# A change to a kernel

A Trainium2 kernel in Tile for eight cores. Each change is traced through the code before it is run; then its result is given, and at the end why.

## The inputs

From the reference program:

~~~python
D_MODEL = 1024
BATCH = 1
SEQ = 1024
DEPTH = 2
GRID_W = 64
CTX_LEN = 256
Q_BLOCK = 128
ROPE_THETA = 10000.0
EPS = 1e-6
N_EVEN = (DEPTH + 1) // 2
N_ODD = DEPTH // 2
A_HEADS = 8
A_Q_LORA = 256
A_KV_LORA = 128
A_NOPE = 64
A_ROPE = 32
A_QK = A_NOPE + A_ROPE
A_V = 64
A_WIDTH = A_HEADS * A_V
B_HEADS = 4
B_D = 64
B_V = 2 * B_D
B_WIDTH = B_HEADS * B_V
E_SIZES = (A_Q_LORA, A_KV_LORA, A_ROPE, A_WIDTH,
           2 * B_HEADS * B_D, 2 * B_HEADS * B_D, B_WIDTH, B_WIDTH)
E_IN = sum(E_SIZES)
E_MIX = A_WIDTH + B_WIDTH
C_HEADS = 8
C_KV_HEADS = 2
C_HD = 128
C_WIDTH = C_HEADS * C_HD
O_SIZES = (C_WIDTH, C_KV_HEADS * C_HD, C_KV_HEADS * C_HD, C_WIDTH)
O_IN = sum(O_SIZES)
kernel_name = 'hybrid_mla_diff_gqa_prefix_trunk'
_drawn_inputs = setup_float32
def setup_float32(seed: int = 0) -> dict:
    key = jax.random.key(0)
    ks = iter(jax.random.split(key, 40))
    def nrm(shape, scale):
        return jax.random.normal(next(ks), shape, jnp.float32) * scale
    def gain(shape):
        return 1.0 + nrm(shape, 0.05)
    D = D_MODEL
    NE, NO = N_EVEN, N_ODD
    inputs = {}
    inputs['x'] = nrm((BATCH, SEQ, D), 1.0)
    inputs['c'] = nrm((BATCH, D), 1.0)
    inputs['ctx'] = nrm((BATCH, CTX_LEN, D), 1.0)
    inputs['c_ctx'] = nrm((D,), 1.0)
    inputs['e_norm_g'] = gain((NE, D))
    inputs['e_w_mod'] = nrm((NE, D, 3 * D), 0.5 * D ** -0.5)
    inputs['e_b_mod'] = nrm((NE, 3 * D), 0.02)
    inputs['e_w_in'] = nrm((NE, D, E_IN), D ** -0.5)
    inputs['a_g_cq'] = gain((NE, A_Q_LORA))
    inputs['a_w_uq'] = nrm((NE, A_Q_LORA, A_HEADS * A_QK), A_Q_LORA ** -0.5)
    inputs['a_g_ckv'] = gain((NE, A_KV_LORA))
    inputs['a_w_ukv'] = nrm((NE, A_KV_LORA, A_HEADS * (A_NOPE + A_V)), A_KV_LORA ** -0.5)
    inputs['a_g_qn'] = gain((NE, A_QK))
    inputs['a_g_kn'] = gain((NE, A_QK))
    inputs['b_g_qn'] = gain((NE, B_D))
    inputs['b_g_kn'] = gain((NE, B_D))
    inputs['b_lam_q1'] = nrm((NE, B_D), 0.1)
    inputs['b_lam_k1'] = nrm((NE, B_D), 0.1)
    inputs['b_lam_q2'] = nrm((NE, B_D), 0.1)
    inputs['b_lam_k2'] = nrm((NE, B_D), 0.1)
    inputs['b_g_out'] = gain((NE, B_V))
    inputs['e_w_out'] = nrm((NE, E_MIX, D), E_MIX ** -0.5)
    inputs['o_norm_g'] = gain((NO, D))
    inputs['o_w_mod'] = nrm((NO, D, 3 * D), 0.5 * D ** -0.5)
    inputs['o_b_mod'] = nrm((NO, 3 * D), 0.02)
    inputs['o_w_in'] = nrm((NO, D, O_IN), D ** -0.5)
    inputs['c_g_qn'] = gain((NO, C_HD))
    inputs['c_g_kn'] = gain((NO, C_HD))
    inputs['o_w_out'] = nrm((NO, C_WIDTH, D), C_WIDTH ** -0.5)
    return inputs
def setup_float32(seed=0):
    import zlib
    import numpy as np
    out = dict(_drawn_inputs(seed))
    spreads = {}
    factors = {'ctx': 4.675,
     'e_norm_g': 8.0,
     'e_b_mod': 4.424,
     'a_g_cq': 8.0,
     'a_w_uq': 5.027,
     'a_g_ckv': 8.0,
     'a_g_qn': 8.0,
     'a_g_kn': 8.0,
     'b_g_qn': 8.0,
     'b_g_kn': 8.0,
     'b_lam_q1': 8.0,
     'b_lam_q2': 8.0,
     'b_lam_k2': 8.0,
     'b_g_out': 8.0,
     'o_norm_g': 8.0,
     'o_b_mod': 8.0,
     'c_g_qn': 8.0,
     'c_g_kn': 8.0}
    for name, (base, spread) in spreads.items():
        noise = np.random.default_rng([zlib.crc32(name.encode()), seed]).standard_normal(out[name].shape)
        drawn = base * np.exp(spread * noise) if base else spread * noise
        out[name] = __import__('jax').numpy.asarray(drawn.astype(out[name].dtype))
    for name, factor in factors.items():
        out[name] = (out[name] * factor).astype(out[name].dtype)
    return out
def setup_inputs():
    return {k: jnp.asarray(v).astype(jnp.bfloat16) for k, v in setup_float32(0).items()}
~~~

## The kernel

This version passes the check below. Parts that the changes do not touch are left out, as marked.

~~~python
import math
from contextlib import ExitStack
import numpy as np
from concourse import bass, masks, mybir
F = mybir.dt.float32
FR = mybir.dt.float32r
H = mybir.dt.float16
BF = mybir.dt.bfloat16
ACT = mybir.ActivationFunctionType
OP = mybir.AluOpType
AX = mybir.AxisListType
RG = [list(range(8))]
EPS = 1e-6
GRID_W = 64
LAM_INIT = 0.8 - 0.6 * math.exp(-0.3 * 0)
def input_shard_spec():
    ax = ("core_a", "core_b", "hbm")
    return {
        "x": (None, ax, None),
        "ctx": (None, ax, None),
        "e_w_mod": (None, None, ax),
        "o_w_mod": (None, None, ax),
        "e_b_mod": (None, ax),
        "o_b_mod": (None, ax),
    }
def _angles(dim):
    n = dim // 4
    inv = 10000.0 ** (-np.arange(n, dtype=np.float64) / n)
    t = np.arange(1024)
    return np.concatenate([(t // GRID_W)[:, None] * inv, (t % GRID_W)[:, None] * inv], -1)
def _slot_tables(dim):
    half = dim // 2
    a = np.zeros((128, 10, half))
    a[:, 2:, :] = _angles(dim).reshape(8, 128, half).transpose(1, 0, 2)
    return np.stack([np.cos(a), np.sin(a)], 1).astype(np.float32).reshape(128, -1)
def kernel(tc, ins, outs):
    nc = tc.nc
    out = outs[0]
    v, a, g, te, sy = nc.vector, nc.scalar, nc.gpsimd, nc.tensor, nc.sync
# ... lines 40 to 46 left out
    with tc.sbuf_pool(name="main", bufs=1) as sp, tc.sbuf_pool(name="arena", bufs=1) as ar, tc.sbuf_pool(name="rot", bufs=2) as rot, ExitStack() as stack:
        TAGS = {
            "ones_f": "SC", "dh128": "kc", "dl128": "GN", "dh32": "CC", "dl32": "SC", "gout": "VL", "gsA": "CC", "gsB": "SC", "gsC": "xc", "kTl": "roa", "VC": "chi", "kf": "clo", "hf": "Qc", "sqT": "kTA", "xn": "qTA", "yT": "hhi", "h1": "hlo", "RK": "qTB", "RVL": "kTB",
            "x1T": "CB", "rf": "SB", "csB": "OB", "lamt": "VL", "kcq": "csC", "q1": "RA", "q1s": "RB", "q1f": "rnd", "qT1": "XV", "G1": "GL",
            "ob0": "rnd", "obq0": "Kc", "obq128": "Qc", "ob128": "CA", "y0": "xl", "y128": "xc", "y1": "xl",
            "y1T": "xc", "x1t": "Qc", "gbc": "Kc", "kn": "xv_", "kt_": "SA", "ksq": "ROB", "res": "rob",
            "smrow": "ROB", "wuq": "qTA2", "wukv": "kTA2", "csA": "OA", "RVC": "ROA",
        }
        OFFS = {
            "wgate": 0, "win1g": 32768, "wmod1": 0, "wout1": 0,
            "xsq": 24576, "gtc": 22528,
            "XA": 16384, "xa": 22528, "gt": 28672, "Q2": 16384, "K2": 18944, "rndk": 21504, "wout": 16384,
            "XB": 32768, "xb": 36864, "sqh": 32768, "gt1": 16384,
            "PT0": 6144, "PT1": 49152, "P_0": 49152, "P_1": 51712, "Pt_0": 54272, "Pt_1": 56832,
            "wmod0": 40960, "ln0": 40960, "ln128": 42496, "ct32": 44032, "sqs": 45952,
        }
        def T(shape, dt, name, pool=sp, tag=None):
            key = tag or name
            if key in OFFS:
                return ar.tile(shape, dt, name=name, tag=name, offset=OFFS[key])
            return pool.tile(shape, dt, name=name, tag=TAGS.get(key, key))
        PSP = {}
        PSP["S"] = stack.enter_context(tc.psum_pool(name="Sp", bufs=2, reuse_waits="tile"))
        PSP["T"] = stack.enter_context(tc.psum_pool(name="Tp", bufs=4, reuse_waits="tile"))
        def S_tile():
            return PSP["S"].tile([128, 1024], F, name="S", tag="S")
        def T_tile(dt=F):
            return PSP["T"].tile([128, 512 if dt is F else 1024], dt, name="T", tag="T")
        def after(later, earlier):
            tc.add_manual_dep(
                later.ins,
                earlier.ins.name,
                mybir.DependencyInfo(mybir.DependencyClass.Sync, mybir.DependencyReason.DATA),
                reason="keep the DMA queues free for the exchange",
            )
# ... lines 82 to 85 left out
        def vec_rows(dst, row, key, n, eng=sy):
            src = ins[key]
            src = src[0, :] if len(src.shape) == 2 else src[:]
            eng.dma_start(out=dst[row : row + n, :], in_=src.rearrange("(k p) -> k p", p=128))
        wmod = [T([128, 8, 384], BF, "wmod0"), None]
        bmod = T([1, 768], BF, "bmod")
        vec_rows(vec, 0, "c", 8)
        vec_rows(vec, 8, "c_ctx", 8)
        sy.dma_start(out=wmod[0][:], in_=ins["e_w_mod"][0].rearrange("(k p) c -> p k c", p=128))
        sy.dma_start(out=bmod[:, 0:384], in_=ins["e_b_mod"][:, :])
        xl = T([128, 1024], BF, "xl")
        xc = T([32, 1024], BF, "xc")
        sy.dma_start(out=xl[:], in_=ins["x"][0])
        sy.dma_start(out=xc[:], in_=ins["ctx"][0])
        win = T([128, 8, 1952], BF, "win")
        wgate = T([128, 8, 1024], BF, "wgate")
        winsrc = ins["e_w_in"][0].rearrange("(k p) c -> p k c", p=128)
        sy.dma_start(out=win[:, :, 416:928], in_=winsrc[:, :, 928:1440])
        vec_rows(vecg, 0, "e_norm_g", 8)
        wuq = T([128, 2, 768], BF, "wuq")
# ... lines 106 to 109 left out
        SM = {}
# ... lines 111 to 127 left out
        def rest_of_loads(gate):
            def put(gate_, *pairs):
                for o_, i_ in pairs:
                    after(sy.dma_start(out=o_, in_=i_), gate_)
            put(
                gate,
                (win[:, :, 928:1440], winsrc[:, :, 1440:1952]),
                (csB[:].rearrange("p a b c -> p (a b c)"), tabB[:, :]),
                (csA[:].rearrange("p a b c -> p (a b c)"), tabA[:, :]),
            )
            for key, (o, n) in SM.items():
                small = g.dma_start(out=smrow[:, o : o + n], in_=ins[key][:, :])
            vec_rows(vecg2, 0, "o_norm_g", 8, g)
            vec_rows(vecg2, 8, "a_g_cq", 2, g)
            vec_rows(vecg2, 10, "a_g_ckv", 1, g)
            put(
                small,
                (win[:, :, 0:416], winsrc[:, :, 0:416]),
                (win[:, :, 1440:1952], winsrc[:, :, 1952:2464]),
                (wuq[:], ins["a_w_uq"][0].rearrange("(k p) c -> p k c", p=128)),
                (wukv[:], ins["a_w_ukv"][0]),
                (csC[:].rearrange("p a b -> p (a b)"), tabC[bass.ds(pid * 128, 128), :]),
                (bmod[:, 384:768], ins["o_b_mod"][:, :]),
            )
        def gate_loads(gate):
            after(sy.dma_start(out=wgate[:, :, 0:512], in_=winsrc[:, :, 416:928]), gate)
            after(sy.dma_start(out=wgate[:, :, 512:1024], in_=winsrc[:, :, 2464:2976]), gate)
        idf = T([128, 128], F, "idf")
        masks.make_identity(nc, idf[:])
        idb = T([128, 128], BF, "idb")
        idh = T([128, 128], H, "idh")
        v.tensor_copy(idb[:], idf[:])
        v.tensor_copy(idh[:], idf[:])
        ones = T([128, 128], FR, "ones")
        ones_f = T([128, 128], F, "ones_f")
        v.memset(ones_f[:], 1.0)
        v.tensor_copy(ones[:], ones_f[:])
        onesb = T([1, 128], BF, "onesb")
        v.memset(onesb[:], 1.0)
        sel = T([1, 4], BF, "sel")
        v.memset(sel[:, 0:2], 1.0)
        v.memset(sel[:, 2:4], 0.0)
        epst = T([128, 1], F, "epst")
        v.memset(epst[:], EPS)
        def rsqrt_mean(dst, ss, n):
            p = ss.shape[0]
            a.activation(dst, ss, ACT.Ln, bias=epst[0:p, :], scale=1.0 / n)
            a.activation(dst, dst, ACT.Exp, scale=-0.5)
        def silu_parts(dst, src, tmp):
            a.activation(tmp, src, ACT.Exp, scale=-1.0)
            v.tensor_scalar(tmp, tmp, 1e18, 1.0, OP.min, OP.add)
            a.activation(tmp, tmp, ACT.Ln)
            a.activation(tmp, tmp, ACT.Exp, scale=-1.0)
            v.tensor_tensor(dst, src, tmp, OP.mult)
        startup = stack.enter_context(ExitStack())
        startup.enter_context(tc.manual_schedule())
        vps = T_tile(BF)
        te.transpose(vps[:, 0:16], vec[:], idb[0:16, 0:16])
        vT = T([128, 16], F, "vT")
        v.tensor_copy(vT[:], vps[:, 0:16])
        sil = T([128, 16], F, "sil")
        silt = T([128, 16], F, "silt")
        silu_parts(sil[:], vT[:], silt[:])
        sT = T([128, 2, 2, 8], BF, "sT")
        v.tensor_copy(sT[:, 0].rearrange("p a b -> p (a b)"), sil[:])
        v.tensor_tensor(
            sT[:, 1].rearrange("p a b -> p (a b)"), sil[:], sT[:, 0].rearrange("p a b -> p (a b)"), OP.subtract
        )
        gT = T([128, 19], F, "gT")
        mall = [T([128, 24, 2], F, f"mall{l}") for l in range(2)]
        def modulation(l):
            mps = T_tile()
            for t in range(3):
                o = mps[:, t * 4 : t * 4 + 4]
                for k in range(8):
                    te.matmul(o, wmod[l][:, k, t * 128 : (t + 1) * 128], sT[:, :, :, k], start=(k == 0), stop=False)
                te.matmul(o, bmod[:, l * 384 + t * 128 : l * 384 + (t + 1) * 128], sel[:], start=False, stop=True)
            m4 = T([128, 3, 2, 2], F, f"m4_{l}")
            v.tensor_copy(m4[:].rearrange("p a b c -> p (a b c)"), mps[:, 0:12])
            ml = T([128, 3, 2], F, f"ml{l}")
            v.tensor_tensor(ml[:], m4[:, :, 0, :], m4[:, :, 1, :], OP.add)
            with tc.collective(replica_groups=RG, shared_outs=[mall[l][:]], sems=1) as cc:
                inc = cc.remote_dma_broadcast_einops(
                    mall[l][:].rearrange("p (r t) w -> p r (t w)", r=8),
                    ml[:].rearrange("p t w -> p (t w)"),
                    remote_sem=cc.sems[0],
                    repeat="R p f -> S p R f",
                )
                cc.wait_inc(cc.sems[0], inc, acquire=[mall[l][:]])
            return cc.triggers[-1]
        am = [T([128, 8, 2], F, f"am{l}") for l in range(2)]
        def scale_shift(l):
            gn = gT[:, 8 * l : 8 * l + 8].unsqueeze(2).broadcast_to([128, 8, 2])
            v.scalar_tensor_tensor(am[l][:], mall[l][:, 8:16, :], 1.0, gn, OP.add, OP.mult)
            return am[l]
        rest_of_loads(modulation(0))
        REG = ((0, 0, 128), (1, 128, 160))
        def keep_busy(n):
            for _ in range(n):
                te.matmul(busy[:, 0:384], wmod[0][:, 0, 0:128], wmod[0][:, 1, :], start=True, stop=True)
        busy = T_tile()
        keep_busy(9)
        xsq = T([128, 1024], F, "xsq")
        diags = []
        for src, p in ((xl, 128), (xc, 32)):
            xst = T([128, 1], F, f"xst{p}")
            a.activation(xsq[0:p], src[:], ACT.Square, accum_out=xst[0:p, :])
            rsqrt_mean(xst[0:p, :], xst[0:p, :], 1024)
            dh = T([128, 128], H, f"dh{p}")
            dl = T([128, 128], H, f"dl{p}")
            v.tensor_scalar(dh[0:p, 0:p], idf[0:p, 0:p], xst[0:p, :], None, OP.mult)
            v.scalar_tensor_tensor(dl[0:p, 0:p], idf[0:p, 0:p], xst[0:p, :], dh[0:p, 0:p], OP.mult, OP.subtract)
            diags.append((dh, dl))
        gps = T_tile(BF)
        te.transpose(gps[:, 0:8], vecg[:], idb[0:8, 0:8])
        v.tensor_copy(gT[:, 0:8], gps[:, 0:8])
        hf = T([128, 8, 160], F, "hf")
        hhi = T([128, 8, 160], H, "hhi")
        hlo = T([128, 8, 160], H, "hlo")
        KG = ((0, 3), (3, 3), (6, 2))
        def turned(dst, src, dhl, p, k):
            for i, dg_ in enumerate(dhl):
                te.matmul(dst, src[:, k * 128 : (k + 1) * 128], dg_[0:p, 0:p], start=(i == 0), stop=(i == 1))
        xpl = []
        for k0, n in KG:
            xps = T_tile()
            for k in range(k0, k0 + n):
                turned(xps[:, (k - k0) * 128 : (k - k0 + 1) * 128], xl, diags[0], 128, k)
            xpl.append(xps[:, 0 : n * 128].rearrange("p (k t) -> p k t", k=n))
        xps = T_tile()
        xpc = xps[:, 0:256].rearrange("p (k t) -> p k t", k=8)
        for k in range(8):
            turned(xpc[:, k, :], xc, diags[1], 32, k)
        am0 = scale_shift(0)
        def shifted(src, k0, n, w, t0, t1):
            ks = slice(k0, k0 + n)
            d = hf[:, ks, t0:t1]
            v.tensor_tensor(d, src, am0[:, ks, w : w + 1].broadcast_to([128, n, t1 - t0]), OP.mult)
            v.tensor_tensor(d, d, mall[0][:, ks, w : w + 1].broadcast_to([128, n, t1 - t0]), OP.add)
            a.copy(hhi[:, ks, t0:t1], d)
        def low_part(eng, ks, t0, t1):
            eng.tensor_tensor(hlo[:, ks, t0:t1], hf[:, ks, t0:t1], hhi[:, ks, t0:t1], OP.subtract)
        for (k0, n), src in zip(KG, xpl):
            shifted(src, k0, n, 0, 0, 128)
        for k0, n in KG:
            low_part(v, slice(k0, k0 + n), 0, 128)
        shifted(xpc, 0, 8, 1, 128, 160)
        low_part(v, slice(0, 8), 128, 160)
        sm = T([128, off], F, "sm")
        def SV(key, lo=0, hi=None):
            o, n = SM[key]
            return sm[:, o + lo : o + (n if hi is None else hi)]
        def proj(ps, w, precise, lat=True, tp=None):
            parts = (hhi, hlo) if precise else (hhi,)
            for i, hp in enumerate(parts):
                for k in range(8):
                    lhs = hp[:, k, 0:128] if lat else hp[:, k, 128:160]
                    te.matmul(
                        ps, lhs, w(k), start=(k == 0 and i == 0), stop=(k == 7 and i == len(parts) - 1),
                        tile_position=tp,
                    )
        def W(c0, c1):
            return lambda k: win[:, k, c0:c1]
        XB = T([128, 8, 128], F, "XB")
        XA = T([128, 8, 192], F, "XA")
        XV = T([128, 8, 194], H, "XV")
        xb = T([32, 8, 128], F, "xb")
        xa = T([32, 8, 192], F, "xa")
        xv_ = T([32, 8, 194], H, "xv_")
        for t_ in (XV, xv_):
            v.memset(t_[:, :, 64:65], 1.0)
            v.memset(t_[:, :, 193:194], 1.0)
        RA = T([128, 10, 192], F, "RA")
        RV = T([128, 10, 194], H, "RV")
        def to_heads(lat, cx, dst):
            with tc.collective(replica_groups=RG, shared_outs=[dst[:]], sems=1) as cc:
                i1 = cc.remote_dma_broadcast_einops(
                    dst[:, 2:10, :], lat[:], remote_sem=cc.sems[0], rearrange="R p S f -> S p R f"
                )
                i2 = cc.remote_dma_broadcast_einops(
                    dst[:, 0:2, :],
                    cx[:],
# ... lines 310 to 314 left out
        cl = S_tile()
        proj(cl[:, 0:512], W(416, 928), True)
        a.copy(XB[:, :, 0:64], cl[:, 0:512].rearrange("p (s d) -> p s d", s=8))
        smps = S_tile()
        for o in range(0, off, 512):
            n = min(512, off - o)
            te.matmul(smps[:, o : o + n], onesb[:], smrow[:, o : o + n], start=True, stop=True)
        a.copy(sm[:], smps[:, 0:off])
        proj(cl[:, 512:1024], W(928, 1440), True)
        lamt = T([128, 2, 64], F, "lamt")
        lamd = T([128, 4], F, "lamd")
        v.tensor_tensor(lamt[:, 0, :], SV("b_lam_q1"), SV("b_lam_k1"), OP.mult)
        v.tensor_tensor(lamt[:, 1, :], SV("b_lam_q2"), SV("b_lam_k2"), OP.mult)
        v.reduce_sum(out=lamd[:, 0:2], in_=lamt[:], axis=AX.X)
        a.activation(lamd[:, 0:2], lamd[:, 0:2], ACT.Exp)
        nlam = T([128, 1], F, "nlam")
        v.tensor_tensor(nlam[:], lamd[:, 1:2], lamd[:, 0:1], OP.subtract)
        v.tensor_scalar(nlam[:], nlam[:], -LAM_INIT, None, OP.add)
        def rope_tables(name, cs, nslot, half, keys, lo, eng=v):
            n = len(keys)
            C = T([128, nslot, n, 2 * half], F, "C" + name)
            Sn = T([128, nslot, n, 2 * half], F, "S" + name)
            gs = T([128, n, 2, 2 * half], F, "gs" + name)
            for i, (key, sc) in enumerate(keys):
                for w in range(2):
                    v.tensor_scalar(gs[:, i, w, :], SV(key, lo, lo + 2 * half), sc * (1 - 2 * w), None, OP.mult)
            for i in range(n):
                for hf_ in range(2):
                    d = slice(hf_ * half, (hf_ + 1) * half)
                    e_ = slice((1 - hf_) * half, (2 - hf_) * half)
                    own = gs[:, i, 0, d].unsqueeze(1).broadcast_to([128, nslot, half])
                    oth = gs[:, i, 1 - hf_, e_].unsqueeze(1).broadcast_to([128, nslot, half])
                    eng.tensor_tensor(C[:, :, i, d], cs[0], own, OP.mult)
                    eng.tensor_tensor(Sn[:, :, i, d], cs[1], oth, OP.mult)
            return C, Sn
        gout = T([128, 128], F, "gout")
        v.tensor_scalar(gout[:], SV("b_g_out"), 1.0 - LAM_INIT, None, OP.mult)
        CB, SB = rope_tables(
            "B", (csB[:, 0], csB[:, 1]), 10, 32, (("b_g_qn", 64**-0.5), ("b_g_kn", 1.0)), 0
        )
        GN = T([128, 64], F, "GN")
        v.scalar_tensor_tensor(GN[:], SV("a_g_qn", 0, 64), 96**-0.5, SV("a_g_kn", 0, 64), OP.mult, OP.mult)
        a.copy(XB[:, :, 64:128], cl[:, 512:1024].rearrange("p (s d) -> p s d", s=8))
        c0c = T_tile()
        chunks = ((0, 416, True), (416, 928, True), (928, 1440, True), (1440, 1952, False))
        for i in range(2):
            for k in range(8):
                for j in (1, 2, 0, 3):
                    c0, c1, pr = chunks[j]
                    if i and not pr:
                        continue
                    te.matmul(
                        c0c[32 * j : 32 * j + 32, 0 : c1 - c0], (hhi, hlo)[i][:, k, 128:160], win[:, k, c0:c1],
                        start=(k == 0 and i == 0), stop=(k == 7 and (i == 1 or not pr)),
                        tile_position=(0, 32 * j),
                    )
        a.copy(xb[:, :, 0:64], c0c[32:64, :].rearrange("p (s d) -> p s d", s=8))
        a.copy(xb[:, :, 64:128], c0c[64:96, :].rearrange("p (s d) -> p s d", s=8))
        RB = T([128, 10, 128], F, "RB")
        gate_loads(to_heads(XB, xb, RB))
        CA, SA = rope_tables(
            "A", (csA[:, 0], csA[:, 1]), 10, 16, (("a_g_qn", 96**-0.5), ("a_g_kn", 1.0)), 64, g
        )
        gps2 = T_tile(BF)
        te.transpose(gps2[:, 0:11], vecg2[:], idb[0:11, 0:11])
        v.tensor_copy(gT[:, 8:19], gps2[:, 0:11])
        c0l = T_tile()
        proj(c0l[:, 0:416], W(0, 416), True)
        ct32 = T([128, 3, 160], F, "ct32")
        chi = T([128, 3, 160], H, "chi")
        clo = T([128, 3, 160], H, "clo")
        sqs = T([128, 256], F, "sqs")
        gc = gT[:, 16:19]
        def latents(ps, p, t0, kr):
            st = T([128, 2], F, f"lst{t0}")
            a.activation(sqs[0:p, 0:256], ps[0:p, 0:256], ACT.Square, scale=1.0 / 16.0, accum_out=st[0:p, 0:1])
            a.activation(sqs[0:p, 0:128], ps[0:p, 256:384], ACT.Square, scale=128**-0.5, accum_out=st[0:p, 1:2])
            rs = T([128, 2], F, f"lrs{t0}")
            rsqrt_mean(rs[0:p, :], st[0:p, :], 1)
            ln = T([128, 384], F, f"ln{t0}")
            a.activation(ln[0:p, 0:256], ps[0:p, 0:256], ACT.Copy, scale=rs[0:p, 0:1])
            v.tensor_scalar(ln[0:p, 256:384], ps[0:p, 256:384], rs[0:p, 1:2], None, OP.mult)
            v.tensor_copy(kr[:, :, 160:192], ps[0:p, 384:416].unsqueeze(1).broadcast_to([p, 8, 32]))
            tp = T_tile()
            for k in range(3):
                te.transpose(tp[:, k * p : (k + 1) * p], ln[0:p, k * 128 : (k + 1) * 128], idf[0:p, 0:p])
            tv = tp[:, 0 : 3 * p].rearrange("q (k t) -> q k t", k=3)
            v.tensor_tensor(ct32[:, :, t0 : t0 + p], tv, gc.unsqueeze(2).broadcast_to([128, 3, p]), OP.mult)
            a.copy(chi[:, :, t0 : t0 + p], ct32[:, :, t0 : t0 + p])
            g.tensor_tensor(
                clo[:, :, t0 : t0 + p], ct32[:, :, t0 : t0 + p], chi[:, :, t0 : t0 + p], OP.subtract
            )
        latents(c0c, 32, 128, xa)
        clv = T_tile()
        proj(clv[:], W(1440, 1952), False)
        def sum_squares(R, d, name):
            src = R[:].rearrange("p s (w d) -> p (s w) d", d=d)
            sq = T([128, 20, d], F, "sq" + name, tag="sqh")
            sq_ = a.activation(sq[:], src, ACT.Square)
            ss = T([128, 20], F, "ss" + name)
            return sq, ss, sq_
        def sum_reduce(sq, ss):
            return v.reduce_sum(out=ss[:], in_=sq[:], axis=AX.X)
        def inv_rms(ss, d, name):
            rs = T([128, 20], F, "rs" + name)
            rsqrt_mean(rs[:], ss[:], d)
            return rs[:].rearrange("p (s w) -> p s w", w=2)
        def rope(eng, src, C, Sn, half, tmp, dst):
            eng.tensor_tensor(tmp[:, :, 0:half], src[:, :, half : 2 * half], Sn[:, :, 0:half], OP.mult)
            eng.tensor_tensor(tmp[:, :, half:], src[:, :, 0:half], Sn[:, :, half:], OP.mult)
            eng.tensor_tensor(src, src, C, OP.mult)
            eng.tensor_tensor(dst, src, tmp, OP.add)
        ncopy = [0]
        def transposed(src, dst, ident, dt):
            per = 4 if dt is F else 8
            for s0 in range(0, 10, per):
                n = min(per, 10 - s0)
                tp = T_tile(dt)
                for s in range(n):
                    te.transpose(tp[:, s * 128 : (s + 1) * 128], src[:, s0 + s, :], ident[:])
                ncopy[0] += 1
                (a.copy if ncopy[0] % 2 else v.tensor_copy)(
                    dst[:, s0 * 128 : (s0 + n) * 128], tp[:, 0 : n * 128]
                )
                yield
        rnd = T([128, 10, 96], FR, "rnd")
        rndf = rnd[:].bitcast(F)
        sqB, ssB, _ = sum_squares(RB, 64, "B")
        sum_reduce(sqB, ssB)
        latents(c0l, 128, 0, XA)
        rsB = inv_rms(ssB, 64, "B")
        (v.tensor_copy)(xv_[:, 0:8:2, 65:193], c0c[96:128, :].rearrange("p (s d) -> p s d", s=4))
        a.copy(xv_[:, 1:8:2, 65:193], c0c[96:128, :].rearrange("p (s d) -> p s d", s=4))
        for i in range(2):
            (a.copy if i == 0 else v.tensor_copy)(
                XV[:, i:8:2, 65:193], clv[:].rearrange("p (s d) -> p s d", s=4)
            )
        QB = T([128, 10, 128], F, "QB", tag="Qc")
        KB = T([128, 10, 128], F, "KB", tag="Kc")
        tmpB = T([128, 10, 2, 64], F, "tmpB", tag="sqh")
        v.tensor_tensor(
            RB[:].rearrange("p s (w d) -> p s w d", w=2), RB[:].rearrange("p s (w d) -> p s w d", w=2),
            rsB.unsqueeze(3).broadcast_to([128, 10, 2, 64]), OP.mult,
        )
        for i, (eng, dst) in ((1, (g, KB)), (0, (v, QB))):
            src = RB[:, :, 64 * i : 64 * i + 64]
            rope(eng, src, CB[:, :, i, :], SB[:, :, i, :], 32, tmpB[:, :, i, :], dst[:, :, 0:64])
        v.tensor_copy(rnd[:, :, 0:64], QB[:, :, 0:64])
        v.tensor_tensor(QB[:, :, 64:128], QB[:, :, 0:64], rndf[:, :, 0:64], OP.subtract)
        ul = S_tile()
        ul1 = T_tile()
        ul2 = T_tile()
        uc = T_tile()
        ups = [
            (ul[:, 0:384], lambda k: wuq[:, k, 0:384], (0, 1), 0, 384),
            (ul[:, 512:896], lambda k: wuq[:, k, 384:768], (0, 1), 1, 384),
            (ul1[:], lambda k: wukv[:, 0:512], (2,), 2, 512),
            (ul2[:], lambda k: wukv[:, 512:1024], (2,), 3, 512),
        ]
        for ps, w, ks, j, n in ups:
            seq = [(k, cp) for k in ks for cp in (chi, clo)]
            for i, (k, cp) in enumerate(seq):
                te.matmul(ps, cp[:, k, 0:128], w(k), start=(i == 0), stop=(i == len(seq) - 1))
        for i in range(4):
            for ps, w, ks, j, n in ups:
                seq = [(k, cp) for k in ks for cp in (chi, clo)]
                if i < len(seq):
                    k, cp = seq[i]
                    te.matmul(
                        uc[32 * j : 32 * j + 32, 0:n], cp[:, k, 128:160], w(k),
                        start=(i == 0), stop=(i == len(seq) - 1), tile_position=(0, 32 * j),
                    )
        for j in range(2):
            hs = slice(4 * j, 4 * j + 4)
            kvl = (ul1[:], ul2[:])[j].rearrange("p (s d) -> p s d", s=4)
            kvc = uc[64 + 32 * j : 96 + 32 * j, :].rearrange("p (s d) -> p s d", s=4)
            a.copy(XA[:, hs, 0:96], ul[:, 512 * j : 512 * j + 384].rearrange("p (s d) -> p s d", s=4))
            a.copy(XA[:, hs, 96:160], kvl[:, :, 0:64])
            v.tensor_copy(xa[:, hs, 0:96], uc[32 * j : 32 * j + 32, 0:384].rearrange("p (s d) -> p s d", s=4))
            v.tensor_copy(xa[:, hs, 96:160], kvc[:, :, 0:64])
        to_heads(XA, xa, RA)
        g.tensor_copy(KB[:, :, 65:128], KB[:, :, 1:64])
        g.memset(KB[:, :, 64:65], 1.0)
        qTB = T([128, 1280], FR, "qTB")
        kTB = T([128, 1280], FR, "kTB")
        for j in range(2):
            hs = slice(4 * j, 4 * j + 4)
            kvl = (ul1[:], ul2[:])[j].rearrange("p (s d) -> p s d", s=4)
            kvc = uc[64 + 32 * j : 96 + 32 * j, :].rearrange("p (s d) -> p s d", s=4)
            a.copy(XV[:, hs, 0:64], kvl[:, :, 64:128])
            v.tensor_copy(xv_[:, hs, 0:64], kvc[:, :, 64:128])
        rv_sent = to_heads(XV, xv_, RV)
        for _ in transposed(QB, qTB, idf, F):
            pass
        for _ in transposed(KB, kTB, idf, F):
            pass
        OB = T([128, 10, 128], H, "OB")
        OA = T([128, 10, 64], H, "OA")
        nb = [0]
        BATCHES = ((range(0, 2), 2), (range(2, 6), 10), (range(6, 10), 10))
        def row_max(qT, kT, d, b):
            slots, nk = BATCHES[b]
            ns = len(slots)
            nmx = T([128, 4], BF, "nmx", rot)
            nmp = T([128, 2, 4], F, "nmp", rot)
            def qk(o, s_, c0, n):
                te.matmul(o, qT[0:d, s_ * 128 : (s_ + 1) * 128], kT[0:d, c0 : c0 + n], start=True, stop=True)
            if nk == 10:
                for i, s_ in enumerate(slots):
                    S = S_tile()
                    for j in range(2):
                        qk(S[:, j * 512 : (j + 1) * 512], s_, 256 + j * 512, 512)
                    v.reduce_max(out=nmp[:, 0, i : i + 1], in_=S[:], axis=AX.X, negate=True)
                    yield
            S = S_tile()
            for i, s_ in enumerate(slots):
                qk(S[:, i * 256 : (i + 1) * 256], s_, 0, 256)
            v.reduce_max(
                out=nmp[:, 1, 0:ns], in_=S[:, 0 : ns * 256].rearrange("p (s k) -> p s k", s=ns), axis=AX.X, negate=True
            )
            if nk == 10:
                v.tensor_tensor(nmx[:, 0:ns], nmp[:, 0, 0:ns], nmp[:, 1, 0:ns], OP.min)
            else:
                v.tensor_copy(nmx[:, 0:ns], nmp[:, 1, 0:ns])
            yield
            mr = T_tile()
            for i in range(ns):
                te.matmul(
                    mr[d : d + 1, i * 128 : (i + 1) * 128], nmx[:, i : i + 1], idb[:], start=True, stop=True,
                    tile_position=(0, d),
                )
            n = ns * 128
            a.copy(qT[d : d + 1, slots[0] * 128 : slots[0] * 128 + n], mr[d : d + 1, 0:n])
            yield
        def values(PT, slots, nk, v0, width, dst):
            per = 2 if width == 128 else 4
            for i0 in range(0, len(slots), per):
                m = min(per, len(slots) - i0)
                O = T_tile()
                Ov = O[:, 0 : m * (width + 1)].rearrange("p (s d) -> p s d", s=m)
                for i in range(m):
                    for k in range(nk):
# ... lines 557 to 559 left out
                        )
                        yield
                rz = T([128, 4], F, "rz4", rot)
                v.reciprocal(rz[:, 0:m], Ov[:, :, width])
                for i in range(m):
                    a.activation(dst[:, slots[0] + i0 + i, :], Ov[:, i, 0:width], ACT.Copy, scale=rz[:, i : i + 1])
                yield
        def take(gen, n=10**6):
            for _ in range(n):
                if next(gen, StopIteration) is StopIteration:
                    return
        def weave(main, side, ratio):
            acc = 0.0
            for _ in main:
                acc += ratio
                take(side, int(acc))
                acc -= int(acc)
        def chain(*gens):
            for x_ in gens:
                for _ in x_:
                    yield
        nPT = [0]
        def soft_values(passes, v0, width, dst):
            pv = iter(())
            for slots, nk in BATCHES:
                PT = T([128, 10, 512], H, f"PT{nPT[0] % 2}")
                nPT[0] += 1
                q0, n = slots[0] * 128, len(slots) * 128
                for k in range(nk):
# ... lines 589 to 595 left out
                    if k:
                        take(pv, 5)
                    yield
                take(pv)
                pv = values(PT, slots, nk, v0, width, dst)
            while next(pv, StopIteration) is not StopIteration:
                take(pv, 5)
                yield
        ROB = T([128, 8, 128], H, "ROB")
        ROA = T([128, 8, 64], H, "ROA")
        rob = T([32, 8, 128], H, "rob")
        roa = T([32, 8, 64], H, "roa")
        def to_tokens(src, lat, cx):
            with tc.collective(replica_groups=RG, shared_outs=[lat[:], cx[:]], sems=1) as cc:
                i1 = cc.remote_dma_broadcast_einops(
                    lat[:], src[:, 2:10, :], remote_sem=cc.sems[0], rearrange="R p S f -> S p R f"
                )
                i2 = cc.remote_dma_broadcast_einops(
                    cx[:],
                    src[:, 0:2, :],
                    remote_sem=cc.sems[0],
                    rearrange="R (S p) t f -> S (t p) R f", sizes={"t": 2},
                )
                cc.wait_inc(cc.sems[0], i1 + i2, acquire=[lat[:], cx[:]])
        GL = T([128, 1024], H, "GL")
        GC = T([32, 1024], H, "GC")
        xT = T([128, 8, 160], BF, "xT")
        def silu_steps(dst, src, tmp):
            a.copy(dst, src)
            a.activation(tmp, src, ACT.Exp, scale=-1.0)
            g.tensor_scalar(tmp, tmp, 1e18, 1.0, OP.min, OP.add)
            yield
            a.activation(tmp, tmp, ACT.Ln)
            a.activation(tmp, tmp, ACT.Exp, scale=-1.0)
            g.tensor_tensor(dst, dst, tmp, OP.mult)
            yield
        def gates():
            gt = T([128, 1024], F, "gt")
            for j in range(2):
                gl = T_tile()
                for k in range(8):
# ... lines 637 to 639 left out
                    if k % 4 == 3:
                        yield
                js = slice(j * 512, (j + 1) * 512)
                yield from silu_steps(GL[:, js], gl[:], gt[:, js])
            gv = GL[:, 512:1024].rearrange("p (h d) -> p h d", h=4)
            g.tensor_tensor(gv, gv, gout[:].unsqueeze(1).broadcast_to([128, 4, 128]), OP.mult)
            glc = T_tile()
            for k in range(8):
# ... lines 648 to 652 left out
                if k % 4 == 3:
                    yield
            gtc = T([64, 512], F, "gtc")
            a.activation(gtc[:], glc[0:64, :], ACT.Exp, scale=-1.0)
            g.tensor_scalar(gtc[:], gtc[:], 1e18, 1.0, OP.min, OP.add)
            yield
            a.activation(gtc[:], gtc[:], ACT.Ln)
            a.activation(gtc[:], gtc[:], ACT.Exp, scale=-1.0)
# ... lines 661 to 665 left out
            g.tensor_tensor(gv, gv, gout[0:32].unsqueeze(1).broadcast_to([32, 4, 128]), OP.mult)
            yield
            for i in range(2):
                xps = T_tile(BF)
                xv = xps[:, 0:640].rearrange("p (k t) -> p k t", k=4)
                for k in range(4):
                    kk = 4 * i + k
                    te.transpose(xv[:, k, 0:128], xl[:, kk * 128 : (kk + 1) * 128], idb[:])
                    te.transpose(xv[:, k, 128:160], xc[:, kk * 128 : (kk + 1) * 128], idb[0:32, 0:32])
                a.copy(xT[:, 4 * i : 4 * i + 4, :], xv)
                yield
        wmod[1] = T([128, 8, 384], BF, "wmod1")
        w1src = ins["o_w_in"][0].rearrange("(k p) c -> p k c", p=128)
        wout = T([128, 8, 1024], BF, "wout")
        win1 = T([128, 8, 1952], BF, "win1", tag="win")
        win1g = T([128, 8, 1024], BF, "win1g")
        def load(gate, *pairs):
            for o_, i_ in pairs:
                after(sy.dma_start(out=o_, in_=i_), gate)
        def win1_load(gate, c0, c1):
            load(gate, (win1[:, :, c0:c1], w1src[:, :, c0:c1]))
# ... lines 687 to 690 left out
        def prologue_a():
            sqA, ssA, _ = sum_squares(RA, 96, "A")
            yield
            sum_reduce(sqA, ssA)
            rsA = inv_rms(ssA, 96, "A")
            yield
            QA = T([128, 10, 128], F, "QA", tag="Qc")
            KA = T([128, 10, 128], F, "KA", tag="Kc")
# ... lines 699 to 704 left out
            v.tensor_tensor(k, k, rsA[:, :, 1:2].broadcast_to([128, 10, 96]), OP.mult)
            yield
            g.memset(KA[:, :, 96:97], 1.0)
            g.tensor_copy(KA[:, :, 0:64], k[:, :, 0:64])
# ... lines 709 to 712 left out
            v.tensor_tensor(QA[:, :, 0:64], q[:, :, 0:64], GN[:].unsqueeze(1).broadcast_to([128, 10, 64]), OP.mult)
            yield
            v.tensor_copy(rnd[:], QA[:, :, 0:96])
            v.tensor_tensor(QA[:, :, 96:128], QA[:, :, 64:96], rndf[:, :, 64:96], OP.subtract)
            yield
            yield from transposed(QA, qTA, idf, F)
            v.tensor_tensor(Q2[:, :, 0:64], QA[:, :, 0:64], rndf[:, :, 0:64], OP.subtract)
            g.tensor_copy(Q2[:, :, 64:128], QA[:, :, 0:64])
            yield
            yield from transposed(KA, kTA, idf, F)
            v.tensor_copy(rndk[:], k[:, :, 0:64])
            v.tensor_tensor(K2[:, :, 64:128], k[:, :, 0:64], rndk[:].bitcast(F), OP.subtract)
            yield
            yield from transposed(Q2, qTA2, idb, BF)
            yield from transposed(K2, kTA2, idb, BF)
        def max_b(b):
            return row_max(qTB, kTB, 64, b)
        def max_a(b):
            return row_max(qTA, kTA, 96, b)
# ... lines 732 to 743 left out
        load(
            rv_sent,
            (wmod[1][:], ins["o_w_mod"][0].rearrange("(k p) c -> p k c", p=128)),
            (win1g[:, :, 0:512], w1src[:, :, 1536:2048]),
            (win1g[:, :, 512:1024], w1src[:, :, 2048:2560]),
# ... lines 749 to 758 left out
        CC, SC = rope_tables(
# ... lines 760 to 763 left out
        for p, rb_, ra_, G_, t0 in ((128, ROB, ROA, GL, 0), (32, rob, roa, GC, 128)):
# ... lines 765 to 784 left out
            for k in range(8):
                te.transpose(tp[:, k * p : (k + 1) * p], y[0:p, k * 128 : (k + 1) * 128], idh[0:p, 0:p])
            a.copy(yT[:, :, t0 : t0 + p], tp[:, 0 : 8 * p].rearrange("q (k t) -> q k t", k=8))
        x1T = T([128, 8, 160], F, "x1T")
        for d in range(8):
# ... lines 790 to 809 left out
        for k in range(8):
            v.tensor_tensor(xn1[:, k, :], x1T[:, k, :], rs1[:], OP.mult)
            for w, t0, t1 in REG:
                if k % 2:
# ... lines 814 to 816 left out
                    )
                else:
                    a.activation(
                        h1[:, k, t0:t1], xn1[:, k, t0:t1], ACT.Identity,
# ... lines 821 to 833 left out
        VL = T([128, 2, 129], H, "VL")
        VC = T([32, 2, 129], H, "VC")
        a.copy(VL[:, :, 0:128], kvp[:, 256:512].rearrange("p (h d) -> p h d", h=2))
        a.copy(VC[:, 0, 0:128], kvq[64:96, 0:128])
        a.copy(VC[:, 1, 0:128], kvq[96:128, 0:128])
        g.memset(VL[:, :, 128:129], 1.0)
        g.memset(VC[:, :, 128:129], 1.0)
# ... lines 841 to 859 left out
        def rope_own(x_, tmp, dst, i, n):
            Ck = CC[:, 0, i, :].unsqueeze(1).broadcast_to([128, n, 128])
            S0 = SC[:, 0, i, 0:64].unsqueeze(1).broadcast_to([128, n, 64])
            S1 = SC[:, 0, i, 64:128].unsqueeze(1).broadcast_to([128, n, 64])
            v.tensor_tensor(tmp[:, :, 0:64], x_[:, :, 64:128], S0, OP.mult)
            v.tensor_tensor(tmp[:, :, 64:128], x_[:, :, 0:64], S1, OP.mult)
            v.tensor_tensor(x_, x_, Ck, OP.mult)
            v.tensor_tensor(dst, x_, tmp, OP.add)
# ... lines 868 to 875 left out
        RK = T([128, 8, 2, 160], H, "RK")
        RVL = T([128, 8, 2, 129], H, "RVL")
        RVC = T([128, 2, 2, 129], H, "RVC")
# ... lines 879 to 910 left out
        for h in range(8):
            te.transpose(qtp[:, h * 128 : (h + 1) * 128], q1f[:, h, :], idh[:])
        a.copy(qT1[:].rearrange("p h t -> p (h t)"), qtp[:])
        gg = S_tile()
        for j in range(2):
# ... lines 916 to 925 left out
        for hp in range(4):
# ... lines 927 to 931 left out
            for i in range(2):
                h = 2 * hp + i
                S = S_tile()
                Ss.append(S)
                for j in range(2):
                    te.matmul(
                        S[:, j * 512 : (j + 1) * 512], qT1[:, h, :], RK[:, 4 * j : 4 * j + 4, kv, 0:128],
                        start=True, stop=True,
                    )
                te.matmul(
                    Tc[:, i * 256 : (i + 1) * 256], qT1[:, h, :],
                    RK[:, :, kv, 128:160].rearrange("d r (t p) -> d t r p", t=2), start=True, stop=True,
                )
                v.reduce_max(out=nm[:, 0, i : i + 1], in_=S[:], axis=AX.X, negate=True)
            v.reduce_max(
                out=nm[:, 1, :], in_=Tc[:].rearrange("p (s k) -> p s k", s=2), axis=AX.X, negate=True
            )
            v.tensor_tensor(nmb[:], nm[:, 0, :], nm[:, 1, :], OP.min)
            O = T_tile()
            Ov = O[:, 0:258].rearrange("p (s d) -> p s d", s=2)
            for i in range(2):
                h = 2 * hp + i
                P = T([128, 1280], H, f"P_{i}")
                a.activation(P[:, 0:1024], Ss[i][:], ACT.Exp, bias=nmb[:, i : i + 1])
                a.activation(P[:, 1024:1280], Tc[:, i * 256 : (i + 1) * 256], ACT.Exp, bias=nmb[:, i : i + 1])
                PT = T([128, 10, 128], H, f"Pt_{i}")
                for k0 in (0, 5):
                    tp = T_tile(H)
                    for k in range(5):
                        te.transpose(tp[:, k * 128 : (k + 1) * 128], P[:, (k0 + k) * 128 : (k0 + k + 1) * 128], idh[:])
                    (a.copy if k0 and i else v.tensor_copy)(
                        PT[:, k0 : k0 + 5, :], tp[:, 0:640].rearrange("p (k t) -> p k t", k=5)
                    )
                for k in range(10):
                    te.matmul(
                        Ov[:, i, :], PT[:, k, :], RVL[:, k, kv, :] if k < 8 else RVC[:, k - 8, kv, :],
                        start=(k == 0), stop=(k == 9),
                    )
# ... lines 970 to 979 left out
        for i in range(2):
            tp = T_tile()
            for k in range(4):
                te.transpose(tp[:, k * 128 : (k + 1) * 128], x1T[:, 4 * i + k, 0:128], idf[:])
            a.copy(x1t[:, 512 * i : 512 * i + 512], tp[:])
            tg = T_tile()
            for k in range(4):
                dg = T([128, 128], FR, "dg", rot)
                v.tensor_scalar(dg[:], idf[:], mall[1][:, 16 + 4 * i + k, 0:1], None, OP.mult)
                te.matmul(tg[:, k * 128 : (k + 1) * 128], ones[:], dg[:], start=True, stop=True)
            a.copy(gbc[:, 512 * i : 512 * i + 512], tg[:])
        ytp = T_tile(H)
        for k in range(8):
# ... lines 993 to 996 left out
        rf = T([128, 1024], F, "rf")
        allr = T([128, 8, 1024], BF, "allr", tag="win")
        for j in range(2):
            js = slice(j * 512, (j + 1) * 512)
# ... lines 1001 to 1009 left out
~~~

## The check

Each version is built for the chip and then run in the instruction-level simulator with its race detector on. The run must end, and the outputs must be finite and agree with the reference within bounds. A version can fail by a data race, a semaphore race, a deadlock, NaN or inf, wrong values, a read of memory that it has not written, or a refusal by the build. The simulator fills memory that was never written with NaN and refuses most reads of bytes that still belong to an earlier tile. Tile gives a tile its slot at its first write; tiles of one tag take their slots in the order in which the code first writes them, while other ready work may be reordered; a deadlock over slots is found when the kernel is built. The race detector takes semaphore waits and drains, with what follows from them, as order. Queue order serves between TensorE's matmuls and transposes, except in the row-tile case below; on another engine it does not order a compute instruction's write after an earlier compute instruction's read, whatever the distance. It also counts as data races, when nothing orders them, two engines on one PSUM bank and 32-partition quadrant, reads included; two matmuls from different row tiles of one tiling mode into one bank and quadrant; and two Pool instructions in which different Q7 cores both read or both write the same 16 partitions, the cores being counted from each operand's start partition. A wait on an engine's compute instruction covers its earlier compute instructions. Most reads of SBUF or PSUM bytes last written under another tensor's name are refused, padding included.

## Change 1, to the kernel above

~~~diff
--- before.py
+++ after.py
@@ -222,11 +222,11 @@
             return am[l]
         rest_of_loads(modulation(0))
         REG = ((0, 0, 128), (1, 128, 160))
-        def keep_busy(n):
+        def keep_busy(n, w):
+            busy = T_tile()
             for _ in range(n):
-                te.matmul(busy[:, 0:384], wmod[0][:, 0, 0:128], wmod[0][:, 1, :], start=True, stop=True)
-        busy = T_tile()
-        keep_busy(9)
+                te.matmul(busy[:, 0:384], w[:, 0:128], w[:, 0:384], start=True, stop=True)
+        keep_busy(9, wmod[0][:, 0, :])
         xsq = T([128, 1024], F, "xsq")
         diags = []
         for src, p in ((xl, 128), (xc, 32)):
@@ -395,6 +395,7 @@
             a.activation(ln[0:p, 0:256], ps[0:p, 0:256], ACT.Copy, scale=rs[0:p, 0:1])
             v.tensor_scalar(ln[0:p, 256:384], ps[0:p, 256:384], rs[0:p, 1:2], None, OP.mult)
             v.tensor_copy(kr[:, :, 160:192], ps[0:p, 384:416].unsqueeze(1).broadcast_to([p, 8, 32]))
+            yield
             tp = T_tile()
             for k in range(3):
                 te.transpose(tp[:, k * p : (k + 1) * p], ln[0:p, k * 128 : (k + 1) * 128], idf[0:p, 0:p])
@@ -404,7 +405,8 @@
             g.tensor_tensor(
                 clo[:, :, t0 : t0 + p], ct32[:, :, t0 : t0 + p], chi[:, :, t0 : t0 + p], OP.subtract
             )
-        latents(c0c, 32, 128, xa)
+        for _ in latents(c0c, 32, 128, xa):
+            pass
         clv = T_tile()
         proj(clv[:], W(1440, 1952), False)
         def sum_squares(R, d, name):
@@ -441,14 +443,14 @@
         rndf = rnd[:].bitcast(F)
         sqB, ssB, _ = sum_squares(RB, 64, "B")
         sum_reduce(sqB, ssB)
-        latents(c0l, 128, 0, XA)
+        lat_ = latents(c0l, 128, 0, XA)
+        next(lat_)
         rsB = inv_rms(ssB, 64, "B")
-        (v.tensor_copy)(xv_[:, 0:8:2, 65:193], c0c[96:128, :].rearrange("p (s d) -> p s d", s=4))
-        a.copy(xv_[:, 1:8:2, 65:193], c0c[96:128, :].rearrange("p (s d) -> p s d", s=4))
+        next(lat_, None)
+        keep_busy(12, win[:, 0, :])
         for i in range(2):
-            (a.copy if i == 0 else v.tensor_copy)(
-                XV[:, i:8:2, 65:193], clv[:].rearrange("p (s d) -> p s d", s=4)
-            )
+            a.copy(xv_[:, i:8:2, 65:193], c0c[96:128, :].rearrange("p (s d) -> p s d", s=4))
+            a.copy(XV[:, i:8:2, 65:193], clv[:].rearrange("p (s d) -> p s d", s=4))
         QB = T([128, 10, 128], F, "QB", tag="Qc")
         KB = T([128, 10, 128], F, "KB", tag="Kc")
         tmpB = T([128, 10, 2, 64], F, "tmpB", tag="sqh")
~~~

### Trace

1. The hunks, in order.
 - Hunk 1: `keep_busy(n, w)` now makes its own `busy = T_tile()` (PSUM pool tag T, 4 slots) and takes its operand rows as `w`. The first call passes `wmod[0][:, 0, :]`.
 - Hunk 2: `latents` gains a `yield` after the `kr` copy, so it becomes a generator.
 - Hunk 3: `latents(c0c, 32, 128, xa)` is drained by a `for` loop.
 - Hunk 4: `latents(c0l, 128, 0, XA)` is stepped by `next(lat_)`, then `inv_rms(ssB, ...)`, then `next(lat_, None)`. `keep_busy(12, win[:, 0, :])` is added. The four copies into `xv_` and `XV` all move to ScalarE and sit after it.

2. Hunk 1, operands. `wmod[0]` is `[128, 8, 384]` BF, so `wmod[0][:, 0, :]` is `[128, 384]`. Then `w[:, 0:128]` is a 128-column stationary operand and `w[:, 0:384]` is a moving operand of 384 columns. The output `busy[:, 0:384]` takes 384 × 4 = 1536 bytes of a 2048-byte bank. The Trainium skill's PSUM page limits one matmul output to one bank, and this fits. The DMA `sy.dma_start(out=wmod[0][:], ...)` writes those bytes, and `modulation(0)` has already read them. Sharing bytes between two read operands makes no hazard.

3. Hunk 1, slot. The tile takes its slot at its first write, and the first write is still the first of nine matmuls, before the tile of `gps`. The order of T tiles at that place is therefore the old one: `mps`, busy, `gps`, `xps`.

4. Hunk 2 and 3, generator semantics. Does any half of `latents` go unrun? For `c0c`, the loop runs to the yield, `pass`, then to the end. For `c0l`, `next(lat_)` runs the squares, `rs`, `ln` and the `kr` copy. `next(lat_, None)` then runs the three transposes, the `ct32` product, the `chi` copy and the `clo` subtraction, and the default absorbs the StopIteration. All statements run once, with `t0`, `p`, `ps` bound to this call. The readers of `chi` and `clo` columns 0:128 are the `ups` matmuls, later in the code. Nothing is lost.

5. Hunk 4, `inv_rms` in the middle. It writes `rsB` from `ssB`, which `sum_reduce(sqB, ssB)` wrote earlier. The moved half of `latents` touches `ln0`, a T tile, `ct32`, `chi`, `clo`, `gc` and `idf`. `rsB` and `ssB` are separate tags of `main`, so there is no shared storage. In code order `rsB` now comes before the transposes rather than after, and neither depends on the other.

6. Arena overlaps. `wmod0` runs from 40960 to 40960 + 6144 = 47104. `ln0` starts at 40960, `ln128` at 42496, `ct32` at 44032 and `sqs` at 45952, all inside it. Does the second `keep_busy` read bytes that now belong to `ln0`? It would with `wmod[0]`, but the call passes `win[:, 0, :]`, and `win` is a tile of `main`. The first call, the only one that reads `wmod[0]`, precedes every first write of those four tiles. The danger is avoided by the operand chosen.

7. Are the bytes of `win` written? The read is `win[:, 0, 0:384]`. The load `(win[:, :, 0:416], winsrc[:, :, 0:416])` writes them, and `proj(c0l[:, 0:416], W(0, 416), True)` has read the same bytes earlier on TensorE. `win1`, with tag `win`, is a later tile, whose first write must wait for all accesses of `win`, the twelve new matmuls included. Those depend on nothing late.

8. T slots around the new tile. In order of first write: `c0c`, `gps2`, `c0l`, tp of the `c0c` latents, `clv`, tp of the `c0l` latents (tp2), busy, `ul1`, `ul2`, `uc`.
 - At `clv`: `c0c` and `c0l` are live; `gps2` and the first tp have had their last reads issued. A slot is available.
 - At tp2: `c0c` and `clv` are live; the last reads of `c0l` (two Squares, the ACT Copy, the `tensor_scalar`, the `kr` copy) all stand before the yield. At least one slot comes free from earlier code.
 - At busy: `c0c`, `clv` and tp2 hold three. The fourth needs only readers that stand earlier in the code.

9. Could the slots be handed out in strict rotation? In rotation `clv` would take the slot of `c0c`, four places earlier, while `c0c` still has reads after `clv`, and the version before the change would have stuck. That version builds, so slots go by what is free, and step 8 stands.

10. After busy: `ul1`, `ul2`, `uc` need three slots. tp2 ends with the `ct32` product, before busy. `c0c` and `clv` end with the four ScalarE copies, which stand before the `ups` matmuls. Busy itself has no reader, so it ends with its twelfth matmul, as the first busy tile ends with its ninth. Do those copies wait on anything behind them? They need `proj(clv)` and the `c0c` matmuls, all earlier. No circle forms, with the code order or with another order that respects it.

11. Accumulation and banks. Each busy matmul has `start=True, stop=True` with K = 128 over all four quadrants, so it is one row tile and its zero region is its own bank. A T tile is 2 KiB, one bank, so `c0c`, `clv` and tp2 cannot lose their bits to it. The previous owner of its bank had ACT or DVE readers, and the slot's release is what the first matmul waits on.

12. The four ScalarE copies. `c0c[96:128, :]` viewed as `[32, 4, 128]` goes to `xv_[:, i:8:2, 65:193]`, slots 0,2,4,6 for i = 0 and 1,3,5,7 for i = 1, columns 65 to 192. Shapes agree. `clv[:]` goes likewise to `XV`, `[128, 4, 128]`. ScalarE may read PSUM, as the skill's PSUM page states, and the output is fp16 in SBUF, so the rule about narrow PSUM writes is not touched. The partition move from 96 to 0 was already used by the old `a.copy` for i = 1. Both copies of a pair now read on one engine, so the ACT against DVE meeting on those banks vanishes.

13. Readers of `xv_` and `XV`: `to_heads(XV, xv_, RV)` comes after the later copies of columns 0:64, and the memsets of columns 64 and 193 stand earlier. Part of `to_heads` is left out, but its inputs are complete at the same place. Columns written by DVE (0:64 of `xv_`) and ACT (65:193) do not overlap.

14. Values. The moved work is the same arithmetic; fp32 to fp16 copies on another engine give rounded copies well inside any bound. Busy reaches no output.

15. Weighing. No fault was followed to a failure. The riskiest new access is the twelve matmuls' read of `win[:, 0, 0:384]` into a fresh T slot; the read is closed by `proj(c0l[:, 0:416], W(0, 416), True)`, and the slot by the `c0l` reads that all precede `yield`. The forecast is that the version should pass.

Verdict before the run: it passes the check (chance of passing: 91 in 100).

### Result

The version passed the check.

## Why change 1 passed

A near version deadlocked:

~~~text
concourse.bass_interp.DeadlockException: Deadlock detected!
Tile VL_1667 (needed by I-1672, InstMemset from kernel.py::841) is waiting for a slot of tag 'VL' (without tag= or offset=, a tile's tag is its name) of pool 'main' (bufs=1); all of that tag's slots are held by gout_382.
Tile sqs_507 (needed by I-509, InstActivation from kernel.py::390) is waiting for a slot of tag 'sqs' (without tag= or offset=, a tile's tag is its name) of pool 'arena' (bufs=1); live tiles on the bytes of that tag's free slots: wmod0_115.
If the tiles on a line above must be live at the same time, raise bufs= for their tag or give some of them another tag.
[cut]
~~~

From that version to this one:

~~~diff
--- before.py
+++ after.py
@@ -223,9 +223,9 @@
         rest_of_loads(modulation(0))
         REG = ((0, 0, 128), (1, 128, 160))
-        def keep_busy(n):
+        def keep_busy(n, w):
             busy = T_tile()
             for _ in range(n):
-                te.matmul(busy[:, 0:384], wmod[0][:, 0, 0:128], wmod[0][:, 1, :], start=True, stop=True)
-        keep_busy(9)
+                te.matmul(busy[:, 0:384], w[:, 0:128], w[:, 0:384], start=True, stop=True)
+        keep_busy(9, wmod[0][:, 0, :])
         xsq = T([128, 1024], F, "xsq")
         diags = []
@@ -448,5 +448,5 @@
         rsB = inv_rms(ssB, 64, "B")
         next(lat_, None)
-        keep_busy(12)
+        keep_busy(12, win[:, 0, :])
         for i in range(2):
             a.copy(xv_[:, i:8:2, 65:193], c0c[96:128, :].rearrange("p (s d) -> p s d", s=4))
~~~

The easiest place to break is the second call of `keep_busy`, which stands after both halves of `latents`. The bytes of `wmod0` run from 40960 to 47104. In `OFFS`, `ln0` (40960), `ln128` (42496), `ct32` (44032) and `sqs` (45952 to 46976) all lie inside them. The line that keeps this right is `keep_busy(12, win[:, 0, :])`. It reads `win`, a tile of `main`, so the last access of `wmod[0]` stays the nine matmuls of the first call, ahead of every tile that reuses its bytes.

The near version's `keep_busy(12)` read `wmod[0]` again. Its message says that `sqs_507` waits for bytes on which `wmod0_115` is live. By the code, `wmod0` is then released only after those twelve matmuls. Their `busy` tile is first written after the `tp` tiles of tag T, whose transposes need `ln`, hence `rs`, `st` and the Square that writes `sqs`. That closes a circle. The line about `VL_1667` and `gout_382` is likely a consequence further down: `gout` is read in `gates`, behind the block.

The deciding rule comes from the message and the code's offsets: a tile cannot take bytes on which a tile written earlier still has an access to come. The build stopped there, so that version was never run.

On a chip. No chip run of this version is shown, and a pass in the simulator leaves that open.

The trace in hindsight. The forecast was right. Step 6 decided it, with step 7 for the new operand. One claim in step 6 is false: "Does the second `keep_busy` read bytes that now belong to `ln0`? It would with `wmod[0]`". With `wmod[0]` the build stops instead: `wmod0` keeps its bytes and `sqs` never gets them, so no stale read occurs. Its range, 40960 to 47104, recounts correctly. Step 9 infers slot assignment from the earlier build, a guess about the builder; step 13 rests partly on the unprinted part of `to_heads`. The pass settles the doubts of steps 8 to 10: the added T tile finds a slot and no circle forms. Step 1 is also wrong that the four copies "all move to ScalarE": `a.copy` already wrote the odd slots of `xv_` and the even slots of `XV`, so only the other two changed engine. The pass settles, in the simulator only, those two moves.

To carry over. When filler matmuls are added later in a kernel, check whether their operand tile shares arena offsets with tiles first written in between. A late read prolongs that tile's life and can deadlock the build.
